# A change to a kernel

A Trainium2 kernel in Tile. Each change is traced through the code before it is run; then its result is given, and at the end why.

## The inputs

From the reference program:

~~~python
D_MODEL = 1024
BATCH = 1
SEQ = 256
DEPTH = 1
D_MIX = D_MODEL
D_CONV = D_MIX // 2
CONV_GROUPS = 8
D_GLA = D_MIX - D_CONV
GLA_HEADS = 4
HEAD_V = D_GLA // GLA_HEADS
HEAD_K = HEAD_V // 2
D_GLA_K = GLA_HEADS * HEAD_K
GATE_RANK = 16
GATE_NORMALIZER = 16.0
CHUNK = 64
D_FF = 2816
CONV_WIDTH = 3
EPS = 1e-6
SPLIT_SIZES = (D_CONV, D_CONV, D_CONV,
               D_GLA_K, D_GLA_K, D_GLA, D_GLA,
               GATE_RANK, GATE_RANK)
D_IN = sum(SPLIT_SIZES)
DEPTH_2 = 2
HEAD_DIM = 64
N_HEADS_TOTAL = D_MODEL // HEAD_DIM
N_HEADS_FOX = N_HEADS_TOTAL // 2
N_HEADS_SB = N_HEADS_TOTAL - N_HEADS_FOX
N_HEADS_SWA = N_HEADS_TOTAL
N_KV_SWA = max(1, N_HEADS_SWA // 8)
WINDOW = 128
Q_BLOCK = 128
ROPE_THETA = 500000.0
ROPE_DIM = HEAD_DIM // 4
D_FF_2 = ((8 * D_MODEL // 3 + 127) // 128) * 128
N_EXPERTS = 8
TOP_K = 2
D_FF_EXPERT = 7 * D_MODEL // 2
D_PLE = 256
LN_EPS = 1e-5
N_EVEN = (DEPTH_2 + 1) // 2
N_ODD = DEPTH_2 // 2
DEEPNORM_ALPHA = (2.0 * DEPTH_2) ** 0.25
def setup_inputs(seed=0):
    out = dict(first_inputs(seed))
    for name, value in second_inputs(seed + 1).items():
        if name != "x":
            out[name + "_2"] = value
    return out
def setup_inputs(seed=0):
    import zlib
    import numpy as np
    out = dict(_drawn_inputs(seed))
    spreads = {}
    factors = {'gate_bias_fwd': 3.655, 'gate_bias_bwd': 3.135, 'c_sinks_2': 7.821, 'router_b_2': 6.476}
    for name, (base, spread) in spreads.items():
        noise = np.random.default_rng([zlib.crc32(name.encode()), seed]).standard_normal(out[name].shape)
        drawn = base * np.exp(spread * noise) if base else spread * noise
        out[name] = jnp.asarray(drawn.astype(out[name].dtype))
    for name, factor in factors.items():
        out[name] = (out[name] * factor).astype(out[name].dtype)
    return out
~~~

## The kernel

This version passes the check below. Parts that the changes do not touch are left out, as marked.

~~~python
from contextlib import ExitStack
import numpy as np
import concourse.bass as bass
import concourse.tile as tile
from concourse import mybir
from concourse._compat import with_exitstack
F32 = mybir.dt.float32
F32R = mybir.dt.float32r
I32 = mybir.dt.int32
AF = mybir.ActivationFunctionType
ALU = mybir.AluOpType
AX = mybir.AxisListType
PSUM = bass.MemoryType.PSUM
P = 128
T = 256
D = 1024
NB = D // P
NFF = 2816 // P
NE = 8
EFF = 3584
EPS = 1e-6
LN_EPS = 1e-5
ALPHA = 4.0 ** 0.25
NEG = -1.0e30
GW = 2048
PLACES = (7, 0, 4, 1, 5, 2, 6, 3)
FEW = 64
# ... lines 28 to 54 stand in the diff
        self.n = 0
        self.at = {}
    def add(self, name, n):
        self.at[name] = (self.n, self.n + n)
        self.n += n
SMALL = Cols()
for _n, _c in (
    ("g_mix_pre", 8), ("g_ffn_pre", 8),
    ("conv_a", 12), ("gla_norm", 1), ("conv_ffn", 132), ("w_lr", 256), ("w_fa", 64),
    ("b_f", 1), ("sinks", 16), ("w_router", 64), ("b_router", 8), ("ln_r_g", 8), ("ln_r_b", 8),
):
    SMALL.add(_n, _c)
CONST = Cols()
CONST_PARTS = {}
for _p, _l in (
    ("all", (("ident", 128), ("ones", 128), ("inv_d", 1), ("inv_e", 1))),
    ("gla", (("a_f", 128), ("a_b", 128), ("b_f", 128), ("b_b", 128))),
    ("att", (("tri", 128), ("ntri_ge", 128), ("nones", 128), ("mb_causal", 384), ("low", 1))),
    ("swa", (("mb_band", 384), ("rot", 128), ("swap", 128), ("cos", 256), ("sin", 256), ("stri", 128))),
    ("moe", (("iota", 128), ("before", 64), ("at_place", 64), ("index", 64))),
):
    _a = CONST.n
    for _n, _c in _l:
        CONST.add(_n, _c)
    CONST_PARTS[_p] = (_a, CONST.n)
MASK = Cols()
for _n, _c in (("gla_f", 128), ("gla_b", 128), ("sb", 128)):
    MASK.add(_n, _c)
def _const_arrays():
    c = np.zeros((P, CONST.n), np.float32)
    def put(name, v):
        a, b = CONST.at[name]
        c[:, a:b] = v
    r = np.arange(P)
    j, i = r[:, None], r[None, :]
    same = (j // 64) == (i // 64)
    put("ident", np.eye(P))
    put("ones", 1.0)
    put("inv_d", 1.0 / D)
    put("inv_e", 1.0 / P)
    put("before", (np.arange(8)[None, :] < np.arange(8)[:, None]).reshape(1, 64))
    put("at_place", np.repeat(np.array(PLACES), 8)[None, :])
    put("index", np.tile(np.arange(8), 8)[None, :])
    put("a_f", ((j <= i) & same) / 16.0)
    put("a_b", ((j >= i) & same) / 16.0)
    put("b_f", ((j > i) & same) / 16.0)
    put("b_b", ((j < i) & same) / 16.0)
    put("tri", j <= i)
    put("ntri_ge", -1.0 * (j >= i))
    put("nones", -1.0)
    put("stri", j < i)
    causal = np.where(i <= j, 0.0, NEG)
    put("mb_causal", np.concatenate([causal, np.zeros((P, P)), causal], 1))
    put("mb_band", np.concatenate([causal, np.where(i > j, 0.0, NEG), causal], 1))
    rot = np.zeros((P, P))
    for h in (0, 64):
        for k in range(8):
            rot[h + 8 + k, h + k] = -1.0
            rot[h + k, h + 8 + k] = 1.0
    put("rot", rot)
    put("swap", np.roll(np.eye(P), 64, axis=1))
    inv = np.float32(500000.0) ** (-np.arange(8, dtype=np.float32) * np.float32(2.0) / np.float32(16))
    ang = np.arange(T, dtype=np.float32)[None, :] * inv.astype(np.float32)[:, None]
    cos = np.ones((P, T), np.float32)
    sin = np.zeros((P, T), np.float32)
    for h in (0, 8, 64, 72):
        cos[h:h + 8] = np.cos(ang)
        sin[h:h + 8] = np.sin(ang)
    put("cos", cos)
    put("sin", sin)
    put("iota", np.broadcast_to(i, (P, P)))
    m = np.zeros((P, MASK.n), np.int32)
    m[:, slice(*MASK.at["gla_f"])] = -1 * ((j <= i) & same)
    m[:, slice(*MASK.at["gla_b"])] = -1 * ((j >= i) & same)
    m[:, slice(*MASK.at["sb"])] = -1 * (j < i)
    sel = np.zeros((16, 8, P), np.float32)
    for h in range(8):
        sel[h, h, :] = -1.0
        sel[8 + h, h, :] = -1.0
    put("low", ((r >= 8) & (r < 16))[:, None] * -1.0)
# ... lines 135 to 211 left out
def block_kernel(ctx: ExitStack, tc: tile.TileContext, A: dict, out: bass.AP):
# ... lines 213 to 223 left out
    mmp = ctx.enter_context(tc.tile_pool(name="mmp", bufs=4, space=PSUM))
# ... lines 225 to 271 left out
    def expert_granules(what, e, j, static=False):
        key, n = dict(up=("moe_gu", 4), down=("moe_dn", 2))[what]
# ... lines 274 to 279 left out
    for half in range(2):
        blocks = [(e, j) for e in range(4 * half, 4 * half + 4) for j in range(7)]
        for up, down in zip(blocks + [None], [None] + blocks):
            for what, block in (("up", up), ("down", down)):
                if block is not None:
                    rest_queue += expert_granules(what, *block, static=True)
    rest_queue += [("rep", 8), ("ple_p", 1)] + rooms + [("ple_g", g) for g in range(4, 8)]
    short = {("w_down", 5), ("w_down", 11), ("ffn_dn", 5), ("ffn_dn", 11)}
    class Stream:
        def __init__(self, queue, pool, depth):
            self.q, self.at, self.raws, self.used = queue, 0, [], {}
            self.halves = []
            for i, kg in enumerate(queue):
                if kg[0] not in ("rep", "room", "room_r"):
                    self.halves += [(i, 0)] if kg in short else [(i, 0), (i, 1)]
            self.first = {}
            for n, (i, h) in enumerate(self.halves):
                self.first.setdefault(i, n)
            self.parts, self.whole = [], 0
            self.live, self.finished = 0, set()
            self.as_is = {i for i, (key, g) in enumerate(queue) if isinstance(g, tuple) and g[0] % 2}
            self.hold = len(queue)
            self.early = [i for i, kg in enumerate(queue) if kg == ("ple_p", 1)]
# ... lines 303 to 313 left out
        def load(self):
            while len(self.raws) < self.cap:
# ... lines 316 to 327 left out
                elif isinstance(g, tuple):
                    src = A[key][bass.ds(expert_at[g[0]] * N_OF[key] + g[1], 1)]
                    nc.sync.dma_start(raw, src.rearrange("o p w -> (o p) w"))
                elif key not in ("room", "room_r"):
# ... lines 332 to 336 left out
        def finish(self, i):
            self.finished.add(i)
            j = self.whole
            while j < len(self.q):
                if j in self.finished:
                    self.whole = j + 1
                elif self.q[j][0] not in ("rep", "room", "room_r"):
# ... lines 344 to 368 left out
        def split_early(self):
            self.split(self.first[self.early[0]] + 2)
        def take(self, key):
            while self.q[self.at][0] in ("rep", "room", "room_r") or self.at in self.taken:
                self.at += 1
            if self.q[self.at][0] != key and self.early and self.q[self.early[0]][0] == key:
                return Granule(self, self.early.pop())
            assert self.q[self.at][0] == key, (self.q[self.at], key)
            self.at += 1
            return Granule(self, self.at - 1)
    class Granule:
        def __init__(self, stream, i):
            self.s, self.i, self.n = stream, i, stream.first[i]
# ... lines 382 to 387 left out
        def free(self, h):
            if self.i not in self.s.as_is:
                self.s.live -= 1
            elif h == 1:
# ... lines 392 to 461 left out
        for tt in range(2):
# ... lines 463 to 496 left out
    class Fill:
        def __init__(self, *gens):
            self.gens = list(gens)
        def step(self, n=1):
            while n and self.gens:
# ... lines 502 to 504 left out
                except StopIteration:
                    self.gens.pop(0)
# ... lines 507 to 529 left out
    def spread(cols):
        ps = bank()
        for i, c in enumerate(cols):
# ... lines 533 to 554 left out
    def turn_in(tt, then, halves=(0, 1)):
# ... lines 556 to 568 left out
    def split_in(a, tt, halves=(0, 1)):
# ... lines 570 to 640 left out
    with tc.tile_pool(name="gla", bufs=1, side="right") as gp, tc.tile_pool(name="gla2", bufs=2, side="right") as gp2:
# ... lines 642 to 681 left out
        for tt in range(2):
# ... lines 683 to 691 left out
        for tt in range(2):
# ... lines 693 to 760 left out
        def scores(hp):
            scs = [atp.tile([P, 2, 2, P], F32, name="sc", tag="at") for _ in range(2)]
            for d in range(2):
                for tt in range(2):
                    ts_ = slice(tt * P, tt * P + P)
                    for r, rows in enumerate(halves):
# ... lines 767 to 777 left out
        def heads_out(hp, masked):
# ... lines 779 to 784 left out
            for d in range(2):
                for c in range(4):
# ... lines 787 to 790 left out
                    for r, rows in enumerate(halves):
# ... lines 792 to 798 left out
        first = scores(0)
# ... lines 800 to 802 left out
        heads_out(0, first)
# ... lines 804 to 830 left out
    with tc.tile_pool(name="cgv", bufs=2, side="right") as cgp:
# ... lines 832 to 845 left out
        first = [mmp.tile([P, 512], F32, name="mm") for _ in range(2)]
# ... lines 847 to 864 left out
        for tt in range(2):
# ... lines 866 to 951 left out
    def pipelined(n, first, second, third, fill):
        held = {}
        for i in range(n + 1):
            if i < n:
                held[i] = first(i)
# ... lines 957 to 962 left out
            if i > 0:
                third(i - 1, held.pop(i - 1))
# ... lines 965 to 969 left out
    with tc.tile_pool(name="att", bufs=1, side="right") as ap_, tc.tile_pool(name="att2", bufs=3, side="right") as aw:
# ... lines 971 to 1013 left out
        for tt in range(2):
# ... lines 1015 to 1067 left out
        def weighted(po, v, cols, ws):
            for r, w in enumerate(ws):
                TE.matmul(po[rows_of(r), 0:T], v[:, 0, cols(r)], w[:, 0:T], start=True, stop=False,
                          skip_group_check=True)
            for r, w in enumerate(ws):
# ... lines 1073 to 1126 left out
        def sb_weights(p, got):
            azs = []
            for pz, sp in zip(*got):
# ... lines 1130 to 1152 left out
        for p in range(4):
# ... lines 1154 to 1156 left out
            sb_values(p, got.pop(p))
# ... lines 1158 to 1223 left out
    with tc.tile_pool(name="swa", bufs=1, side="right") as ap_, tc.tile_pool(name="swa2", bufs=3, side="right") as aw:
# ... lines 1225 to 1264 left out
        def swa_scores(p):
# ... lines 1266 to 1280 left out
            return [softmax_rows(ss, SM("sinks", 2 * p + r), mx) for r, (ss, mx) in enumerate(got)]
# ... lines 1282 to 1349 left out
                V.tensor_tensor(ge, ge, C("before").rearrange("p (a b) -> p a b", a=8), op=ALU.mult)
# ... lines 1351 to 1379 left out
        main.stop = main.first[queue.index(("moe_gu", 0))] + 2
        def fill():
# ... lines 1382 to 1386 left out
            elif count[0] > 22 and count[0] <= 30:
# ... lines 1388 to 1393 left out
    with tc.tile_pool(name="moe", bufs=1, side="right") as mp, tc.tile_pool(name="moe2", bufs=2, side="right") as mw, \
# ... lines 1395 to 1433 left out
            V.tensor_tensor(le, other, own, op=ALU.is_le)
            V.tensor_tensor(le, le, by8("before"), op=ALU.mult)
            V.tensor_tensor(lt, lt, le, op=ALU.max)
            V.tensor_reduce(pos, lt, axis=AX.X, op=ALU.add)
            V.tensor_tensor(perm, pos.unsqueeze(1).to_broadcast([P, 8, 8]), by8("at_place"), op=ALU.is_equal)
            V.tensor_tensor(le, perm, by8("index"), op=ALU.mult)
            V.tensor_reduce(t8, le, axis=AX.X, op=ALU.add)
            V.tensor_copy(who, t8)
            for e in range(1, 8):
                expert_at[e] = nc.values_load(who[0:1, e:e + 1], engines=(mybir.EngineType.SP,), min_val=0, max_val=7)
        def leftover():
            t8 = t8b
            V.tensor_scalar(cap, pos, 3.5, float(P - FEW), op0=ALU.is_gt, op1=ALU.mult)
            V.tensor_scalar(cap, cap, float(FEW), None, op0=ALU.add)
            V.tensor_tensor(t8, cnt, cap, op=ALU.subtract)
            V.tensor_reduce(pos[:, 0:1], t8, axis=AX.X, op=ALU.max)
            V.tensor_scalar(pos[:, 0:1], pos[:, 0:1], 0.0, None, op0=ALU.max)
            V.tensor_copy(cnti, pos[:, 0:1])
            tc.keep_in_program_order(V.tensor_scalar(slot, sel8, -1000.0, 1000.0, op0=ALU.mult, op1=ALU.add))
            V.tensor_tensor(slot, slot, rank, op=ALU.add)
            in_order(slot_w, slot)
        def in_order(dst, src):
            t = st.tile([P, 8, 8], F32, name="rt_ge", bufs=1)
            for tt in range(2):
                V.tensor_tensor(t, perm, src[:, tt].unsqueeze(1).to_broadcast([P, 8, 8]), op=ALU.mult)
                V.tensor_reduce(dst[:, tt], t, axis=AX.X, op=ALU.add)
        touched = []
        def slots_of(dst, rk, e, tt, scale=None):
            V.tensor_scalar(dst, C("iota")[:, :dst.shape[-1]], rk[:, tt, e:e + 1], scale,
                            op0=ALU.is_equal, op1=ALU.bypass if scale is None else ALU.mult)
        def gather_few(rk, e):
            xg = mp.tile([P, NB, 2 * FEW], F32, name="xgf")
            oh = st.tile([P, 2, 2 * FEW], F32, name="ohf", bufs=1)
            of = [slice(i * FEW, i * FEW + FEW) for i in range(2)]
            for tt in range(2):
                for i in range(2):
                    slots_of(oh[:, tt, of[i]], rk, e + 2 * i, tt)
            for b in range(2):
                ps = atp.tile([P, 4, 2 * FEW], F32, name="xgp", tag="at")
                for c in range(4):
                    k = 4 * b + c
                    for tt in range(2):
                        TE.matmul(ps[:, c], X[:, tt, k * P:k * P + P], oh[:, tt],
                                  start=(c == 0 and tt == 0), stop=(c == 3 and tt == 1))
                S.activation(xg[:, 4 * b:4 * b + 4], ps, AF.Copy)
                yield [(xg[:, :, h], oh[:, :, h]) for h in of]
        def gather(rk, e, wait=None):
            xg = mp.tile([P, NB, 2, P], F32R, name="xg", tag="xg")
            def products(ps, b, tt):
                for i in range(4):
                    k = 4 * b + i
                    TE.matmul(ps[:, i], X[:, tt, k * P:k * P + P], oh[:, tt],
                              start=(tt == 0 and i == 0), stop=(tt == 1 and i == 3))
            def room():
                return mmp.tile([P, 4, P], F32, name="xgp", tag="mm")
            if wait is not None:
                oh = first_oh[0]
                banks = [room() for _ in range(2)]
                products(banks[0], 0, 0)
                wait()
                products(banks[1], 1, 0)
            else:
                oh = new_slots()
                for tt in range(2):
                    slots_of(oh[:, tt], rk, e, tt)
            for b in range(2):
                ks = slice(4 * b, 4 * b + 4)
                if wait is None:
                    ps = room()
                    products(ps, b, 0)
                    products(ps, b, 1)
                else:
                    products(banks[b], b, 1)
                    ps = mw.tile([P, 4, P], F32, name="v", tag="sg")
                    for i in range(4):
                        g, c = SM("ln_r_g", 4 * b + i), SM("ln_r_b", 4 * b + i)
                        if i % 2:
                            V.tensor_scalar(ps[:, i], banks[b][:, i], g, c, op0=ALU.mult, op1=ALU.add)
                        else:
                            S.activation(ps[:, i], banks[b][:, i], AF.Identity, scale=g, bias=c)
                S.activation(xg[:, ks, 0], ps, AF.Copy)
                V.tensor_tensor(xg[:, ks, 1], ps, xg[:, ks, 0], op=ALU.subtract)
                yield xg, oh
        def add_up(u, tt, ps, first):
            cs = slice(u * 512, u * 512 + 512)
            if first:
                V.scalar_tensor_tensor(Y[:, tt, cs], X[:, tt, cs], ALPHA, ps, op0=ALU.mult, op1=ALU.add)
            else:
                V.tensor_tensor(Y[:, tt, cs], Y[:, tt, cs], ps, op=ALU.add)
        class ExpertOfFew:
            def __init__(self, e, xg, oh, rk, cb):
                self.e, self.xg, self.rk, self.cb = e, xg, rk, cb
                self.hts, self.py = [], None
                self.oh = oh
            def gates(self):
                oh = self.oh
                self.gT = mw.tile([P, T], F32R, name="gTf", bufs=1)
                self.gs = mw.tile([P, 1], F32, name="gslotf", bufs=1)
                def turn():
                    pt = bank()
                    for tt in range(2):
                        for s in range(2):
                            TE.matmul(pt[rows_of(s), tt * P:tt * P + P], oh[:, tt], ident,
                                      start=(tt == 0), stop=(tt == 1), skip_group_check=True)
                    S.activation(self.gT, pt[:, :T], AF.Copy)
                    put_off.append(slot_gates)
                def slot_gates():
                    pt = bank()
                    for tt in range(2):
                        for s in range(2):
                            TE.matmul(pt[rows_of(s), 0:1], oh[:, tt], self.cb[:, tt, self.e:self.e + 1],
                                      start=(tt == 0), stop=(tt == 1), skip_group_check=True)
                    S.activation(self.gs, pt[:, 0:1], AF.Copy)
                put_off.append(turn)
            def up(self, j, before=iter(()), soon=False):
                ps = mmp.tile([P, 512], F32, name="mm")
                for q in range(4):
                    if q == 2:
                        run(before)
                    g = granule("moe_gu")
                    for half in range(2):
                        w, k = g.get(half), 2 * q + half
                        for t in range(2):
                            TE.matmul(ps[rows_of(t)], self.xg[:, k], w[:, t * 512:t * 512 + 512],
                                      start=(k == 0), stop=(k == NB - 1), skip_group_check=True)
                        g.free(half)
                    flush_once()
                    next(before, None)
                sg = mw.tile([P, T], F32, name="sgf")
                def gated():
                    tc.keep_in_program_order(act(sg, ps[:, 0:T], AF.Silu))
                    tc.keep_in_program_order(V.tensor_tensor(sg, sg, ps[:, T:], op=ALU.mult))
                    put_off.append(turn)
                def turn():
                    pt = bank()
                    for m in range(2):
                        tc.keep_in_program_order(TE.transpose(pt[:, m * P:m * P + P], sg[:, m * P:m * P + P], ident))
                    ht = mh.tile([P, 2, P], F32, name="ht")
                    V.tensor_copy(ht, pt[:, :T].rearrange("p (a b) -> p a b", a=2))
                    self.hts.append(ht)
                if soon:
                    gated()
                else:
                    put_off.append(gated)
            def down(self, j, after=iter(())):
                if self.py is None:
                    self.py = bank()
                for t in range(2):
                    g = granule("moe_dn")
                    for m in range(2):
                        w = g.get(m)
                        for s in range(2):
                            TE.matmul(self.py[rows_of(s)], self.hts[j][:, m, rows_of(t)], w[:, s * 512:s * 512 + 512],
                                      start=(j == 0 and t == m == 0), stop=(j == 6 and t == m == 1),
                                      skip_group_check=True)
                        g.free(m)
                    flush_once()
                    next(after, None)
            def finish(self, last=None):
                yh, yl = (mw.tile([P, 512], F32R, name="yf", tag="sg") for _ in range(2))
                S.activation(yh, self.py, AF.Copy, scale=self.gs)
                V.scalar_tensor_tensor(yl, self.py, self.gs, yh, op0=ALU.mult, op1=ALU.subtract)
                def scatter(tt):
                    ps = [bank() for _ in range(2)]
                    for n, y in enumerate((yh, yl)):
                        for u in range(2):
                            TE.matmul(ps[u], self.gT[rows_of(u), tt * P:tt * P + P], y[rows_of(u)],
                                      start=(n == 0), stop=(n == 1))
                    for u in range(2):
                        add_up(u, tt, ps[u], False)
                        if last is not None:
                            last(u, tt)
                def both():
                    for tt in range(2):
                        scatter(tt)
                def one(tt):
                    scatter(tt)
                    if tt == 0:
                        put_off.append(lambda: one(1))
                put_off.append(both if last is not None else lambda: one(0))
        class Expert:
            def __init__(self, e, xg, oh, rk, cb):
                self.e, self.xg, self.oh, self.cb = e, xg, oh, cb
                self.hts, self.py = [], []
                self.gT = mw.tile([P, T], F32R, name="gT")
                self.gs = mw.tile([P, 1], F32, name="gslot")
            def gates(self):
                e, gt_ = self.e, self.oh
                def turn():
                    pt = bank()
                    for tt in range(2):
                        TE.transpose(pt[:, tt * P:tt * P + P], gt_[:, tt], ident)
                    S.activation(self.gT, pt[:, :T], AF.Copy)
                    put_off.append(slot_gates)
                def slot_gates():
                    pt = bank()
                    for tt in range(2):
                        TE.matmul(pt[:, 0:1], gt_[:, tt], self.cb[:, tt, e:e + 1], start=(tt == 0), stop=(tt == 1))
                    S.activation(self.gs, pt[:, 0:1], AF.Copy)
                put_off.append(turn)
            def up(self, j, before=iter(()), soon=False):
                pg = mmp.tile([P, 512], F32, name="mm")
                pu = mmp.tile([P, 512], F32, name="mm")
                def columns(part, gu):
                    return part.rearrange("p (t h c) -> p t h c", t=2, h=2)[:, :, gu]
                for q in range(4):
                    if q == 2:
                        run(before)
                    g = granule("moe_gu")
                    for half in range(2):
                        (hi, lo), k = g.get(half), 2 * q + half
                        for gu, ps in enumerate((pg, pu)):
                            mm3(ps.rearrange("p (t c) -> p t c", t=2), self.xg[:, k, 0], self.xg[:, k, 1],
                                columns(hi, gu), columns(lo, gu), start=(k == 0), stop=(k == NB - 1))
                        g.free(half)
                    flush_once()
                    next(before, None)
                sg = mw.tile([P, 512], F32, name="sg")
                def gated():
                    tc.keep_in_program_order(act(sg, pg, AF.Silu))
                    tc.keep_in_program_order(V.tensor_tensor(sg, sg, pu, op=ALU.mult))
                    put_off.append(turn)
                def turn():
                    pt = bank()
                    for q in range(4):
                        TE.transpose(pt[:, q * P:q * P + P], sg[:, q * P:q * P + P], ident)
                    if soon:
                        split(pt)
                    else:
                        put_off.append(lambda: split(pt))
                def split(pt):
                    hh = mh.tile([P, 4, P], F32R, name="hh")
                    hl = mh.tile([P, 4, P], F32R, name="hl")
                    pv = pt.rearrange("p (a b) -> p a b", a=4)
                    S.activation(hh, pv, AF.Copy)
                    V.tensor_tensor(hl, pv, hh, op=ALU.subtract)
                    self.hts.append((hh, hl))
                if soon:
                    gated()
                else:
                    put_off.append(gated)
            def down(self, j, after=iter(())):
                if not self.py:
                    self.py = [bank(), bank()]
                for q in range(2):
                    g = granule("moe_dn")
                    for half in range(2):
                        hi, lo = g.get(half)
                        kk = 2 * q + half
                        hh, hl = self.hts[j]
                        for n in range(2):
                            w = slice(n * 512, n * 512 + 512)
                            mm3(self.py[n], hh[:, kk], hl[:, kk], hi[:, w], lo[:, w],
                                start=(j == 0 and kk == 0), stop=(j == 6 and kk == 3))
                        g.free(half)
                    flush_once()
                    next(after, None)
            def finish(self, last=None):
                ys = []
                for n in range(2):
                    yh, yl = ((mh if n else mw).tile([P, 512], F32R, name="y", tag=t)
                              for t in (("hh", "hl") if n else ("sg", "sg")))
                    S.activation(yh, self.py[n], AF.Copy, scale=self.gs)
                    V.scalar_tensor_tensor(yl, self.py[n], self.gs, yh, op0=ALU.mult, op1=ALU.subtract)
                    ys.append((yh, yl))
                def scatter(u, tt):
                    ps = bank()
                    for n, y in enumerate(ys[u]):
                        TE.matmul(ps, self.gT[:, tt * P:tt * P + P], y, start=(n == 0), stop=(n == 1))
                    add_up(u, tt, ps, not touched)
                def all_at_once():
                    for tt in range(2):
                        for u in range(2):
                            scatter(u, tt)
                            last(u, tt)
                def one(tt):
                    for u in range(2):
                        scatter(u, tt)
                    if tt == 0:
                        put_off.append(lambda: one(1))
                    else:
                        touched.append(self.e)
                put_off.append(all_at_once if last is not None else lambda: one(0))
        def experts(rk, cb, half, end=None):
            coming = gather(rk, 4 * half)
            before = None
            for e in range(4 * half, 4 * half + 4):
                if before is None:
                    got = [next(coming)]
                ex = Expert(e, *got[0], rk, cb)
                ex.up(0, coming)
                if before is not None:
                    before.down(6)
                    before.finish()
                ex.gates()
                for j in range(1, 7):
                    ex.up(j, soon=(j == 6 and e % 4 == 3))
                    if j == 6 and e % 4 < 3:
                        coming = gather(rk, e + 1)
                        got = []
                        ex.down(5, (got.append(next(coming)) for _ in range(1)))
                    else:
                        ex.down(j - 1)
                before = ex
            if end is not None:
                end.load()
            before.down(6, iter(()) if end is None else end.split_p())
            before.finish(None if end is None else end.norm().sums)
        def all_experts(wait, end):
            steps = lanes()
            now, coming, got, wanted = {}, {}, {}, []
            def inputs(e):
                if e % 2 == 0:
                    coming[e] = gather(slot_w, e)
                    got[e] = next(coming[e])
                elif e in (1, 5):
                    coming[e], coming[e + 2] = gather_few(slot_w, e), iter(())
                    for got[e], got[e + 2] in coming[e]:
                        yield
                    return
                yield
            coming[0] = gather(slot_w, 0, wait)
            got[0] = next(coming[0])
            run(coming[0])
            for n, (what, e, j) in enumerate(steps):
                if what == "up":
                    if j == 0:
                        now[e] = (ExpertOfFew if e % 2 else Expert)(e, *got[e], slot_w, comb_w)
                    now[e].up(j, coming[e], soon=(e, j) == (7, 6))
                    if j == (0 if e else 1):
# ... lines 1764 to 1775 stand in the diff
                    continue
                now[e].down(j, after)
                if j == 6:
                    now[e].finish()
                if (e, j) == (6, 6):
                    main.split_early()
        class End:
            def load(self):
                self.pt = mw.tile([P, 2, T], F32, name="pt", tag="sg")
                tc.keep_in_program_order(nc.gpsimd.dma_start(self.pt, A["pt"][1]))
                self.a = None
            def room(self, item):
                return stream[0].other(item).rearrange("p (n d) -> p n d", n=2)
            def split_p(self):
                pts = Split(mp, 2, "pts", "xg")
                self.ple = Ple(mw, pts, self.room(("room", 0)))
                yield
                pts.put(0, self.pt, 2)
                yield
            def norm(self):
                nonlocal X
                def split(tt):
                    if self.a is None:
                        self.a = Parts(*(stream[0].other(("room_r", n)).rearrange("p (k t) -> p k t", k=NB) for n in range(2)))
                    split_in(self.a, tt)
                X = self.room(("room", 1))
                return LayerNorm(None, split, AF.Sigmoid, self.room(("rep", 8)), src=Y)
            def rest(self):
                def out_part(u, tt, cs):
                    nc.sync.dma_start(out[tt, :, cs], X[:, tt, cs])
                side = self.ple.side(True)
                next(side)
                flush_once()
                run(side)
                assert len(put_off) == 4
                todo, put_off[:] = put_off[:2], put_off[2:]
                for turn in todo:
                    turn()
                run(self.ple.gate(self.a, out_part, 2))
        put_off.append(gates)
        X_moe, end = X, End()
        def wait():
            ranks(1)
            sort()
            main.stop = len(main.halves)
        all_experts(wait, end)
        end.rest()
        flush()
        most = nc.values_load(cnti[0:1, 0:1], min_val=0, max_val=T)
        with tc.If(most > 0):
            X = X_moe
            latest[:] = []
            table(AF.Silu)
            stream[0] = Stream(rest_queue, *main.pools[0])
            stream[0].pools, stream[0].turn = main.pools, 0
            for tt in range(2):
                V.tensor_tensor(R8["slot2"][:, tt], slot[:, tt], cap, op=ALU.subtract)
            end = End()
            experts(R8["slot2"], comb, 0)
            flush()
            experts(R8["slot2"], comb, 1, end)
            end.rest()
            flush()
def kernel(**inputs):
    import concourse.bacc as _bacc
    import concourse.tile as _tile
    from concourse.bass_utils import run_bass_kernel_spmd as _run
    packed = _pack_inputs(inputs)
    nc = _bacc.Bacc("TRN2", target_bir_lowering=False, num_devices=1)
    arrays, A = {}, {}
    for name, a in packed.items():
        a = np.ascontiguousarray(a)
        arrays[f"in_{name}_dram"] = a
        A[name] = nc.dram_tensor(f"in_{name}_dram", a.shape, mybir.dt.from_np(a.dtype), kind="ExternalInput").ap()
    out = nc.dram_tensor("out_0_dram", (2, P, D), F32, kind="ExternalOutput").ap()
    with _tile.TileContext(nc) as tc:
        block_kernel(tc, A, out)
    r = _run(nc, [arrays], core_ids=[0])
    got = r.results[0]["out_0_dram"]
    return np.ascontiguousarray(got).reshape(1, T, D)
~~~

## The check

Each version is built for the chip and then run in the instruction-level simulator with its race detector on. The run must end, and the outputs must be finite and agree with the reference within bounds. A version can fail by a data race, a semaphore race, a deadlock, NaN or inf, wrong values, a read of memory that it has not written, or a refusal by the build. The simulator fills memory that was never written with NaN and refuses most reads of bytes that still belong to an earlier tile. Tile gives a tile its slot at its first write; tiles of one tag take their slots in the order in which the code first writes them, while other ready work may be reordered; a deadlock over slots is found when the kernel is built.

## Change 1, to the kernel above

~~~diff
--- before.py
+++ after.py
@@ -28,27 +28,28 @@
 LAG = 2
 def lanes():
     many, few = ([(i, j) for i in range(n, 8, 2) for j in range(7)] for n in range(2))
-    sizes = [3, 2, 2] + [2, 2, 2, 1] * 3
+    groups = ([2, 2, 2, 1] * 3 + [2, 2, 3], [3, 2, 2] + [2, 2, 2, 1] * 2 + [2, 2, 1, 2])
     steps, m, f = [], 0, 0
-    def some_of_few(n):
-        nonlocal f
-        if n == 2:
-            group = [("down", f - 1), ("up", f), ("up", f + 1), ("down", f)]
-        else:
-            group = [("down", f - 1), ("up", f)]
-        steps.extend((what, *few[i]) for what, i in group if i >= 0)
-        f += n
-    for n, size in enumerate(sizes):
-        for i in range(m, m + size):
+    for a, b in zip(*groups):
+        for i in range(m, m + a):
             steps.append(("up", *many[i]))
             if i:
                 steps.append(("down", *many[i - 1]))
-        m += size
-        some_of_few(1 if n == 0 else size)
-    steps.append(("down", *many[-1]))
-    assert m == len(many) and f == len(few) - 2
-    some_of_few(2)
+        m += a
+        ups, downs = [("up", *few[i]) for i in range(f, f + b)], [("down", *few[i]) for i in range(max(f - 1, 0), f + b - 1)]
+        if f and b == 1:
+            steps += downs + ups
+        elif f:
+            steps += [downs[0], ups[0]]
+            if m == len(many):
+                steps.append(("down", *many[-1]))
+            for x in zip(ups[1:], downs[1:]):
+                steps += x
+        else:
+            steps += [ups[0], ups[1], downs[0], ups[2], downs[1]]
+        f += b
     steps.append(("down", *few[-1]))
+    assert m == len(many) and f == len(few)
     return steps
 class Cols:
     def __init__(self):
@@ -1764,12 +1765,12 @@
                         now[e].gates()
                     if e == 7 and j == 5:
                         end.load()
-                    if j == 6 and e < 6:
+                    if j == 6 and e < 6 and e % 2 == 0:
                         wanted.append(e + 2)
-                    if e == 0 and j == LAG - 1:
+                    if e == 0 and j == 1:
                         wanted.append(1)
                     continue
-                after = inputs(wanted.pop(0)) if e % 2 == 0 and wanted else iter(())
+                after = inputs(wanted.pop(0)) if e % 2 == 0 and wanted else inputs(5) if (e, j) == (3, 5) else iter(())
                 if (e, j) == (7, 6):
                     now[e].down(j, end.split_p())
                     now[e].finish(end.norm().sums)
~~~

### Trace

1. The hunks in order.
- `lanes()`: `sizes` and `some_of_few` give way to the pair `groups`. The order of all up/down steps for odd ("few") and even ("many") experts changes, and with it the order of granules, of `put_off` work, and of first writes to tags `at`, `mm` and `sg`.
- `wanted`: only even `e` appends `e + 2`. `LAG - 1` becomes `1`.
- `after`: `inputs(5)` is now called at `(e, j) == (3, 5)`. This touches `xgf` and `ohf` (one buffer) and two `at` banks.

2. Totals. The first list is `[2,2,2,1]*3 + [2,2,3]`, which is 21 + 7 = 28 in 15 groups. The second is 7 + 14 + 7 = 28, also in 15 groups. `assert m == len(many) and f == len(few)` holds. The old constant `len(few) - 2` belonged to the removed final group of two, so nothing disagrees.

3. First trip, n=0, a=2, b=3: up(0,0), up(0,1), down(0,0), then up(1,0), up(1,1), down(1,0), up(1,2), down(1,1). Are the inputs of expert 1 there by up(1,0)? After up(0,1), `wanted.append(1)` runs. down(0,0) pops it, and its two calls `next(after, None)` drive both `b` halves of `gather_few`, so `got[1]` and `got[3]` are set. The later `run(before)` on `coming[1]` finds only the end of the generator. The constant change is neutral, since `LAG = 2`. This closes.

4. Do the granules follow the new order? `take` asserts only the key, and the lines that build the queue are left out. How far loading runs ahead of `expert_at[1]` is also in left-out lines, and no verdict is drawn from it.

5. Running sums. Many after each group: 2,4,6,7,9,11,13,14,16,18,20,21,23,25,28. Few: 3,5,7,9,11,13,14,16,18,20,21,23,25,26,28. Even inputs: up(0,6) is many[6] in group n=3 and is followed at once by down(0,5), which pops 2. The single `xg` slot is free after up(0,6), so this closes.

6. `inputs(5)`: few[12] is (3,5) and few[13] is (3,6). Group n=6 starts with f=13, b=1 and takes `steps += downs + ups`, giving down(3,5) and then up(3,6). So the new `xgf` is written in program text before up(3,6) reads the old one, with one buffer. Is that a slot cycle? The copy into the new `xgf` waits for the old tile's release, which needs the matmuls of up(3,6). Those need weights, the old `xgf` and an `mm` slot; none of these needs the new `xgf`. The fifth-last `mm` tile, `pg` of (2,4), is freed by gating work written earlier. The gather's `at` banks may stay full meanwhile, but up(3,6)'s matmuls use `mm`. Ready matmuls may pass the blocked ones, so no cycle is shown. `ohf` of experts 1 and 3 was read by `gates` of (3,0) long before.

7. Tail, n=14: up(6,4), down(6,3), up(6,5), down(6,4), up(6,6), down(6,5), then down(7,4), up(7,5), down(6,6), up(7,6), down(7,5), and last down(7,6). That listing takes many[25..27] as (6,4) to (6,6), which agrees with 28 = 4 × 7. `end.load()` at up(7,5) now takes an `sg` slot for `pt` before expert 6's `finish` asks for two (`yh`, `yl`). With `moe2` at `bufs=2`, `yl` waits until `pts.put(0, self.pt, 2)` has read `pt`. The put needs `pt` and the `xg` slot, free after up(6,6), and on the printed lines does not need `yl`. It can go ahead as ready work; the body of `put` is left out, so a doubt remains but no cycle is shown.

8. Does `assert len(put_off) == 4` still hold? After up(7,5), the two flushes of down(6,6) run `gated` and `turn`. Expert 6's `one(0)` and `one(1)` go in up(7,6). The turn of (7,6) goes in down(7,5), assuming `flush_once` runs one item. The queue is empty before down(7,6), as in the old tail. Nothing here points to a change.

9. Who initialises `Y`? `add_up` writes `Y` without reading it only when `first` is true:
`V.scalar_tensor_tensor(Y[:, tt, cs], X[:, tt, cs], ALPHA, ps, ...)`.
An even expert passes `not touched`. A few expert passes `False`: `add_up(u, tt, ps[u], False)`, which is `V.tensor_tensor(Y[:, tt, cs], Y[:, tt, cs], ps, op=ALU.add)`. So expert 0's scatters must be issued before any scatter of expert 1.

10. Old order, as the test of that requirement: few counts ran 1,3,5,7,9 and many counts 3,5,7,9,11. down(1,6) was the first step of the few part of group n=4 (f=7). down(0,6) came with up(2,0), i=7, in group n=3. Up to down(1,6) there were also down(2,0) and further flushes, so expert 0's `one(0)` and `one(1)` ran first.

11. New order. After n=2, m=6 and f=7. Group n=3, a=1: up(0,6), down(0,5). Then b=2 with f=7: `downs` starts at few[6] = (1,6), so the steps are down(1,6), up(3,0), up(3,1), down(3,0). down(0,6) is many[6]'s down, and it is appended only at i=7, in group n=4, after up(2,0). down(1,6) therefore precedes down(0,6).

12. Can the deferral save it? down(1,6) ends with `now[e].finish()`, which appends `lambda: one(0)`. up(3,0) has four `flush_once()` calls, up(3,1) four, down(3,0) two and up(2,0) four. Expert 0's `finish` is not called until down(0,6) has ended. `scatter(0)` of expert 1 is traced well before, and `one(1)` follows it.

13. Can reordering save it? The tracked accesses are taken in program order: expert 1's `tensor_tensor` reads and writes `Y`, and expert 0's write comes later and must follow it. The dependency preserves the wrong order. Since `touched` is still empty, expert 0's later `first` write also replaces `Y` wholly with `ALPHA * X + ps`, and expert 1's share is lost.

14. What does the first read of `Y` meet? The allocation of `Y` is left out. No printed line writes `Y` other than `add_up`. If it is a tile of this phase, the slot is taken by this very instruction, and the read finds NaN fill or bytes of an earlier tile. If it holds older values of its own, the run stays finite but expert 1's output is missing.

15. Weighing. The `Y` order is certain on every schedule. The single `xgf` buffer and the `sg` slot held by `pt` are possible slot waits, with no cycle found. The earliest symptom of the certain fault should be the VectorE add in expert 1's scatter reading `Y` before anything has written it. Wrong values are the alternative if `Y` already holds data. The forecast is a refused or unwritten read of `Y`.

Verdict before the run: it reads memory that it has not written, or goes out of bounds (chance of passing: 3 in 100).

### Result

The version read memory that it had not written, or went out of bounds.

~~~text
RuntimeError: Attempt to read data for sbuf tensor Y_7775 (id: 994) accessed memory that's potentially conflicting with
  - kT_6720 (line 1231, id: 823)
  - xT_7621 (line 1313, id: 978)
~~~

## Trying a fix

Steps 9 to 13 found this. `Y_7775` is the `Y` that expert 1's scatter adds into before expert 0 has initialised it; `kT_6720` and `xT_7621` are earlier tiles whose bytes it meets. Initialisation must follow each block's first scatter, which keeps the new step order.

~~~diff
--- before.py
+++ after.py
@@ -1516,7 +1516,8 @@
                 V.tensor_tensor(xg[:, ks, 1], ps, xg[:, ks, 0], op=ALU.subtract)
                 yield xg, oh
-        def add_up(u, tt, ps, first):
+        def add_up(u, tt, ps):
             cs = slice(u * 512, u * 512 + 512)
-            if first:
+            if (u, tt) not in touched:
+                touched.append((u, tt))
                 V.scalar_tensor_tensor(Y[:, tt, cs], X[:, tt, cs], ALPHA, ps, op0=ALU.mult, op1=ALU.add)
             else:
@@ -1602,5 +1603,5 @@
                                       start=(n == 0), stop=(n == 1))
                     for u in range(2):
-                        add_up(u, tt, ps[u], False)
+                        add_up(u, tt, ps[u])
                         if last is not None:
                             last(u, tt)
@@ -1702,5 +1703,5 @@
                     for n, y in enumerate(ys[u]):
                         TE.matmul(ps, self.gT[:, tt * P:tt * P + P], y, start=(n == 0), stop=(n == 1))
-                    add_up(u, tt, ps, not touched)
+                    add_up(u, tt, ps)
                 def all_at_once():
                     for tt in range(2):
@@ -1713,6 +1714,4 @@
                     if tt == 0:
                         put_off.append(lambda: one(1))
-                    else:
-                        touched.append(self.e)
                 put_off.append(all_at_once if last is not None else lambda: one(0))
         def experts(rk, cb, half, end=None):
~~~

Each of the four `(u, tt)` blocks is now written once as `ALPHA * X + ps` by whichever scatter comes first, and every later expert adds. `X` is replaced only at the end, and the conditional pass finds all four keys present. Banks and step order stay as in the version that built. What remains is a later fault hidden by this one, such as a changed granule order. Chance of passing: 85 in 100.

The patched version passed the check.

The run confirms that the fault is gone and that no later one was hidden behind it; the patched version was not run on a chip. The patch cures the fault: the first scatter into a block now starts it. It keeps the whole step order and adds no wait of its own. Another place to mend is `groups`, with down(0,6) put before down(1,6), which would change the order aimed at; that was not run. The removal of the `touched.append(self.e)` branch was not tested alone.

## Why change 1 failed

The rule that decides the case is that the starting write of an accumulator must come before every access that only adds. The check enforces it here: it refuses most reads of bytes that still belong to an earlier tile. That the refused read is the VectorE add is likely, since the message names no instruction.

Before the change, down(0,6) stood one group ahead of down(1,6), so expert 0 scattered first. A chip would be harmed too, by the code (not run): expert 0's later starting write replaces `Y` and drops expert 1's share.

The trace in hindsight. The forecast was right. Steps 9 and 11 decided it. The running sums, both totals of 28, few[12] as (3,5), the tail order and the 14 flushes before down(0,6) recount correctly. Step 12's "traced well before" and step 8 rest on the left-out body of `flush_once`; step 14 rests on the left-out allocation of `Y`, and the message settles its alternative towards an earlier tile's bytes. The slot doubts of steps 6 and 7 (`xgf`, and `pt` in `sg`) and the granule order of step 4 stand unchanged in the patched version, whose build and simulator run met no cycle, and the assertion of step 8 held there.

To carry over. When a schedule change lets several producers reach a shared accumulator in a new order, find which one does the starting write and check that it still comes before every producer that is hard-coded to add.
